# A change to a kernel

A Trainium2 kernel in raw Bass. Each change is traced through the code before it is run; then its result is given, and at the end why.

## The inputs

From the reference program:

~~~python
D_MODEL = 1024
BATCH = 1
SEQ = 512
DEPTH = 1
HEAD_DIM = 64
ATTN_WIDTH = D_MODEL // 2
N_ATTN_HEADS = ATTN_WIDTH // HEAD_DIM
N_KV_HEADS = 2
KV_WIDTH = N_KV_HEADS * HEAD_DIM
WINDOW = 128
BLOCK = 128
ROPE_THETA = 500000.0
ROTARY_DIM = HEAD_DIM // 4
POOL_WINDOWS = (2, 4, 8, 16)
N_POOL_GROUPS = len(POOL_WINDOWS)
POOL_WIDTH = D_MODEL // 2
POOL_GROUP_WIDTH = POOL_WIDTH // N_POOL_GROUPS
MIX_WIDTH = ATTN_WIDTH + POOL_WIDTH
IN_WIDTH = ATTN_WIDTH + 2 * KV_WIDTH + POOL_WIDTH
D_FF = 2816
EPS = 1e-6
DEPTH_2 = 2
CHUNK = 64
ROPE_THETA_2 = 10000.0
A_Q_HEADS = (D_MODEL // 2) // HEAD_DIM
A_KV_HEADS = A_Q_HEADS // 4
A_WINDOW = 128
A_PREV_CHUNKS = A_WINDOW // CHUNK
B_KEY_DIM = 128
B_VAL_DIM = 128
B_HEADS = (D_MODEL // 2) // B_VAL_DIM
B_BLOCK = 32
C_HEADS = D_MODEL // HEAD_DIM
C_PREV_CHUNKS = 8
REL_CLIP = 128
CONV_WIDTH = 3
A_Q_DIM = A_Q_HEADS * HEAD_DIM
A_KV_DIM = A_KV_HEADS * HEAD_DIM
B_QK_DIM = B_HEADS * B_KEY_DIM
B_V_DIM = B_HEADS * B_VAL_DIM
def setup_inputs(seed=0):
    out = dict(first_inputs(seed))
    for name, value in second_inputs(seed + 1).items():
        if name != "x":
            out[name + "_2"] = value
    return out
def setup_inputs(seed=0):
    import zlib
    import numpy as np
    out = dict(_drawn_inputs(seed))
    spreads = {}
    factors = {'sink_logits': 64.0, 'even_sinks_2': 64.0, 'hgrn_norm_w_2': 7.749, 'ffn_conv_b_2': 3.335}
    for name, (base, spread) in spreads.items():
        noise = np.random.default_rng([zlib.crc32(name.encode()), seed]).standard_normal(out[name].shape)
        drawn = base * np.exp(spread * noise) if base else spread * noise
        out[name] = jnp.asarray(drawn.astype(out[name].dtype))
    for name, factor in factors.items():
        out[name] = (out[name] * factor).astype(out[name].dtype)
    return out
~~~

## The kernel

This version passes the check below. Parts that the changes do not touch are left out, as marked.

~~~python
import concourse.bass as bass
import numpy as np
from concourse import mybir
from contextlib import ExitStack
F32 = mybir.dt.float32
F32R = mybir.dt.float32r
U32 = mybir.dt.uint32
ALU = mybir.AluOpType
ACT = mybir.ActivationFunctionType
P = 128
T = 512
D = 1024
KD = D // P
# ... lines 14 to 24 left out
PAIR = 2 * KD * P
# ... lines 26 to 42 left out
class Stage:
    def __init__(self, name, kind, pairs, groups, evac, first=0, lead=0):
        self.name, self.kind, self.pairs, self.groups, self.evac = name, kind, pairs, groups, evac
        self.first, self.lead = first, lead
        self.woven = evac in ("stream", "split", "weave", "weave_add", "weave_hold")
    def tile_ends(self):
# ... lines 49 to 51 left out
        return [self.lead + KD * (j + 1) for j in range(self.groups)] if self.woven else []
STAGES = [
# ... lines 54 to 58 left out
    Stage("in3", "in", 12, 16, "stream", lead=64), Stage("out3", "in", KD // 2, 2 * KD, "split", first=4),
# ... lines 60 to 64 left out
    _s.q0, _s.g0, _s.p0 = _q, _g, _p
# ... lines 66 to 93 left out
    if step < 2 * KD or step >= 2 * KD * pairs or step % 4:
        return None
    return first.q0 + step // (2 * KD) + 1, step % (2 * KD) // 4
PIECED = [p[0] for a, b in WOVEN for g in range(2 * KD * (BY[a].pairs + BY[b].pairs))
# ... lines 98 to 104 stand in the diff
        eng.wait_ge(sem, count)
def chunk(t, m, width=T):
    if isinstance(m, int):
        return t[:, m * width:(m + 1) * width]
    return t[:, bass.ds(m * width, width)]
def column(t, c):
    return t[:, c:c + 1] if isinstance(c, int) else t[:, bass.ds(c, 1)]
def repeat(eng, n, body, first=0, last=0):
# ... lines 113 to 124 left out
def build(nc, x_t, vecs, weights, mixer_consts, pool_tab, small_consts, pool_w, sinks, rel_bias, out_t, scratch, skew, stop=None):
# ... lines 126 to 128 left out
    with ExitStack() as ctx:
        base = nc.sbuf_base
        place = [(base + 31) // 32 * 32]
        ROOM = T * 4
        def at(name, shape, dt, offset):
            return nc.alloc_sbuf_tensor_at(name, shape, dt, offset=offset)
        def new(name, words, dt=F32):
            t = at(name, [P, words], dt, place[0])
            place[0] += (words * 4 + 31) // 32 * 32
            return t
        def sem(name):
            return ctx.enter_context(nc.semaphore(name))
        act_at = place[0]
        act = new("act", 2 * KF * T, F32R)
        x_at = place[0]
        x_split = new("x_split", 2 * KD * T, F32R)
        h = new("h", KD * T)
        raw = new("raw", 2 * PAIR)
        w_hi = new("w_hi", 2 * PAIR, F32R)
# ... lines 148 to 153 stand in the diff
        sq = new("sq", 2 * T)
        ssum = new("ssum", T)
        rstd = new("rstd", T)
        vec = new("vec", NVEC)
# ... lines 158 to 160 left out
        arena_words = (place[0] - base + 3) // 4
        ctx.enter_context(nc.sbuf_tensor("arena", [P, arena_words], F32))
        ident, mean_d, mean_head = small[:, 0:P], small[:, P:2 * P], small[:, 2 * P:3 * P]
        proj = at("proj", [P, 24 * T], F32, act_at)
        mconst = at("mconst", [P, 3 * T], F32, act_at + 24 * ROOM)
# ... lines 166 to 170 left out
        squares = at("squares", [P, KD * T], F32, act_at)
        open_hi = at("open_hi", [P, PAIR], F32R, act_at + 8 * ROOM)
        open_lo = at("open_lo", [P, PAIR], F32R, act_at + 12 * ROOM)
        y = at("y", [P, KD * T], F32, x_at)
        up_at = lambda n, words, k: at(n, [P, words], F32, act_at + k * ROOM)
        pool_at = act_at + 14 * ROOM
        pw = at("pw", [P, 4 * P], F32, pool_at)
        ptab = at("ptab", [P, 4 * TAIL], F32, pool_at + ROOM)
        csum = at("csum", [P, T + 1 + 2 * PAD], F32, pool_at + 6 * ROOM)
        pool_e = at("pool_e", [P, T + 1], F32, pool_at + 8 * ROOM)
        PLACE = [list(range(10)), [0, 1, 2, 3, 20, 21, 22, 23, 4, 16, 5, 17, 6, 18, 7, 19, 0, 8, 9, 1, 10, 11]]
        g_vtok = [up_at("g_vtok0", T, 10), up_at("g_vtok1", T, 2)]
        g_swap = [up_at("g_swap0", T, 11), up_at("g_swap1", T, 3)]
        g_exps = [up_at("g_exps0", 4 * T, 16), up_at("g_exps1", 4 * T, 12)]
        g_turned = [[up_at("g_turned00", 2 * T, 12), up_at("g_turned01", 2 * T, 20)],
                    [up_at("g_turned10", 2 * T, 4), up_at("g_turned11", 2 * T, 6)]]
        hf, hv, hq, hg = (proj[:, k * T:(k + 4) * T] for k in (0, 4, 16, 20))
# ... lines 188 to 194 stand in the diff
        biases = up_at("biases", 4 * T, 22)
        mask3 = up_at("mask3", P, 26)
        ps = ctx.enter_context(nc.psum_tensor("ps", [P, 8 * T], F32))
        bank = lambda b, n=1: ps[:, b * T:(b + n) * T]
        STATS_BANK, WARM_BANK = 4, 7
        SCORE_BANK, TURN_BANK = 4, 6
# ... lines 201 to 220 left out
        evacuated = sem("evacuated")
# ... lines 222 to 249 left out
        csum_done = sem("csum_done")
        csum_used = sem("csum_used")
        pool_diff = sem("pool_diff")
# ... lines 253 to 258 stand in the diff
        w_max = sem("w_max")
        w_probs = sem("w_probs")
        w_normed = sem("w_normed")
        w_turned = sem("w_turned")
# ... lines 263 to 315 left out
        def pool_gpsimd(eng):
            for g, w in enumerate(POOL_WINDOWS):
# ... lines 318 to 322 left out
                eng.tensor_tensor(pool_e[:, :], csum[:, PAD + half:PAD + half + T + 1], csum[:, PAD - half:PAD - half + T + 1],
                                  ALU.subtract).then_inc(csum_used, 1)
                eng.wait_ge(csum_used, g + 1)
                eng.tensor_tensor(pool_e[:, :], pool_e[:, :], ptab[:, g * TAIL:g * TAIL + T + 1], ALU.mult).then_inc(pool_step, 1)
                eng.wait_ge(pool_step, 2 * g + 1)
                eng.tensor_tensor(gated[:, :], pool_e[:, 0:T], pool_e[:, 1:T + 1], ALU.add).then_inc(pool_step, 1)
                eng.wait_ge(pool_step, 2 * g + 2)
                eng.tensor_tensor(own, gated[:, :], own, ALU.subtract).then_inc(pool_diff, 1)
        def skewed(hd):
            return skew[hd, 0:5 * P * P].rearrange("(p w) -> p w", w=5 * P)[:, P - 1:P - 1 + T]
        def bias_gpsimd(eng):
            for hd in range(16):
# ... lines 335 to 338 left out
                if hd >= 4:
                    eng.wait_ge(w_max, 8 * (hd // 2 - 1))
                eng.dma_start(own, skewed(hd)).then_inc(bias_landed[hd % 2], 16)
                eng.wait_ge(bias_landed[hd % 2], 16 * (hd // 2 + 1))
# ... lines 343 to 348 stand in the diff
                i, k = divmod(g - 1, st.first)
                return i, k, k == st.first - 1
            i, k = divmod(g - 1 - st.first * KD, KD - st.first)
            return KD + i, st.first + k, k == KD - st.first - 1
# ... lines 353 to 358 left out
        PARTS = ((0, 1), (2,), (3,))
        NPARTS = len(PARTS)
        STEPS = KD * NPARTS
        def blocks_of(u):
            c, s = divmod(u, NPARTS)
            own, at_ = [], 0
            for n in PARTS[s]:
                own.append((n, at_, (n + 1) * P))
                at_ += (n + 1) * P
            return c, s, own, at_
        def rows_up_to(u):
            c, s = divmod(u, NPARTS)
            return 2 * (NB * c + PARTS[s][0])
        def pair_bank(c):
            return bank(1 + c % 2 * 2)
        def weigh_at(u, hh):
            return chunk(weigh, u % 2 * 2 + hh)
        def turned_at(u):
            return turned[:, u % 2 * 2 * T:(u % 2 + 1) * 2 * T].rearrange("p (a t) -> p a t", a=2)
        def row_col(u, hh=0, n=1):
# ... lines 379 to 385 stand in the diff
                pe.wait_ge(w_normed, u + 1)
                if u >= 1:
                    pe.wait_ge(w_copied, u)
                for hh in range(2):
# ... lines 390 to 411 stand in the diff
                pe.wait_ge(w_copied, u + 1)
                if s == 0 and c >= 2:
                    pe.wait_ge(w_mix, c - 1)
                for n, at_, w in own:
                    for j in range(n + 1):
                        for hh in range(2):
                            vc = (c // 4 * NB + j) * T + c % 4 * P + 64 * hh
                            ins = pe.matmul(pair_bank(c)[64 * hh:64 * hh + 64, n * P:(n + 1) * P], v_tok[:, vc:vc + 64],
                                            turned_at(u)[:, hh, at_ + j * P:at_ + (j + 1) * P], start=j == 0, stop=j == n)
                ins.then_inc(w_weighed, 1)
        def slot_act(eng, i):
            u = i - 2
            if 0 <= u < STEPS:
                w = blocks_of(u)[3]
                eng.wait_ge(w_turned, u + 1)
# ... lines 427 to 429 left out
                eng.activation(turned_at(u)[:, :, 0:w], both[:, :, 0:w], ACT.Copy).then_inc(w_copied, 1)
            c, s = divmod(i - 6, NPARTS)
            if s == 0 and 0 <= c < KD:
                eng.wait_ge(w_weighed, NPARTS * (c + 1))
                eng.activation(chunk(mix_hi, c), pair_bank(c), ACT.Copy).then_inc(w_mix_hi, 1)
            if 0 <= i < STEPS:
                c, s, own, _ = blocks_of(i)
                for part, (n, at_, w) in enumerate(own):
                    for hh in range(2):
                        eng.wait_ge(w_max, rows_up_to(i) + 2 * part + hh + 1)
# ... lines 440 to 445 stand in the diff
                c, s, own, _ = blocks_of(u)
                rows = 2 * len(own)
                eng.wait_ge(w_probs, rows_up_to(u) + rows)
                link(eng.reciprocal(INV[:, part_col(u, n=rows)], ROW[:, part_col(u, n=rows)]))
                for part, (n, at_, w) in enumerate(own):
                    for hh in range(2):
                        p = weigh_at(u, hh)[:, at_:at_ + w]
                        ins = eng.tensor_scalar(p, p, INV[:, part_col(u, part, hh)], None, ALU.mult)
                ins.then_inc(w_normed, 1)
            if 0 <= i < STEPS:
                c, s, own, _ = blocks_of(i)
                eng.wait_ge(w_scores, i + 1)
                for part, (n, at_, w) in enumerate(own):
                    for hh in range(2):
                        if s == 0 and part == 0:
# ... lines 461 to 467 stand in the diff
            if s == 0 and 0 <= c < KD:
                eng.wait_ge(w_mix_hi, c + 1)
                eng.tensor_tensor(chunk(mix_lo, c), pair_bank(c), chunk(mix_hi, c).bitcast(F32), ALU.subtract).then_inc(w_mix, 1)
        GPARTS = (((0,), (1,), (2,), (3,)), ((0, 1), (2,), (3,)))
        GSTEPS = [4 * len(p) for p in GPARTS]
        def grouped_blocks(a, u):
            c, s = divmod(u, len(GPARTS[a]))
            own, at_, keys = [], 0, 0
            for n in GPARTS[a][s]:
                lo, hi = max(0, n - ATTENTIONS[a]["back"]), min(NB - 1, n + ATTENTIONS[a]["ahead"])
                own.append((n, lo, hi, at_, (hi - lo + 1) * P))
                at_ += (hi - lo + 1) * P + 1
# ... lines 480 to 484 left out
        def grouped_col(u, part=0, hh=0, n=1):
            return slice(4 * (u % 4) + 2 * part + hh, 4 * (u % 4) + 2 * part + hh + n)
# ... lines 487 to 496 left out
        def grouped_pe(pe, a, i):
            u0 = a * GSTEPS[0]
            u = i - 2
            if 0 <= u < GSTEPS[a]:
                c, s, own, _ = grouped_blocks(a, u)
# ... lines 502 to 504 left out
                for hh in range(2):
                    to = 0
                    for n, lo, hi, at_, w in own:
                        for j in range(hi - lo + 1):
                            ins = pe.transpose(bank(TURN_BANK + hh)[:, to:to + P], exps_at(a, u, hh)[:, at_ + j * P:at_ + (j + 1) * P], ident)
                            to += P
                ins.then_inc(g_turned_ps, 1)
            if 0 <= i < GSTEPS[a]:
                c, s, own, _ = grouped_blocks(a, i)
# ... lines 514 to 519 left out
                for n, lo, hi, at_, w in own:
                    for hh in range(2):
                        rows = slice(64 * hh, 64 * hh + 64)
                        keys = tile_at(a, KEYS[a]) if hh == c // 2 else g_swap[a]
                        ins = pe.matmul(bank(SCORE_BANK + hh)[:, to:to + w], tile_at(a, ROPED[a][1 + c])[rows, n * P:(n + 1) * P],
                                        keys[rows, lo * P:(hi + 1) * P], start=True, stop=True)
# ... lines 526 to 528 left out
            if 0 <= u < GSTEPS[a]:
                c, s, own, _ = grouped_blocks(a, u)
# ... lines 531 to 536 left out
                for n, lo, hi, at_, w in own:
# ... lines 538 to 547 left out
        def grouped_act(eng, a, i):
            u0 = a * GSTEPS[0]
            u = i - 2
            if 0 <= u < GSTEPS[a]:
# ... lines 552 to 556 left out
                eng.activation(g_turned_at(a, u)[:, :, 0:w], both[:, :, 0:w], ACT.Copy).then_inc(g_copied, 1)
            c = mixed_at(a, i)
            if c is not None:
                eng.wait_ge(g_weighed, u0 + len(GPARTS[a]) * (c + 1))
                eng.activation(chunk(mix_hi, c), pair_bank(c), ACT.Copy).then_inc(mix_hi_ready, 1)
            if 0 <= i < GSTEPS[a]:
                c, s, own, _ = grouped_blocks(a, i)
                for part, (n, lo, hi, at_, w) in enumerate(own):
                    for hh in range(2):
                        eng.wait_ge(g_max, grouped_rows(a, i) + 2 * part + hh + 1)
                        p = exps_at(a, i, hh)[:, at_:at_ + w + 1]
                        eng.activation(p, p, ACT.Exp, bias=NEG[:, grouped_col(i, part, hh)], scale=-1.0,
                                       accum_out=ROW[:, grouped_col(i, part, hh)]).then_inc(g_exped, 1)
        def grouped_dve(eng, a, i, link):
            u0 = a * GSTEPS[0]
            u = i - 1
            if 0 <= u < GSTEPS[a]:
                c, s, own, _ = grouped_blocks(a, u)
                rows = 2 * len(own)
                eng.wait_ge(g_exped, grouped_rows(a, u) + rows)
                link(eng.reciprocal(INV[:, grouped_col(u, n=rows)], ROW[:, grouped_col(u, n=rows)]))
                for part, (n, lo, hi, at_, w) in enumerate(own):
                    for hh in range(2):
                        p = exps_at(a, u, hh)[:, at_:at_ + w]
                        ins = eng.tensor_scalar(p, p, INV[:, grouped_col(u, part, hh)], None, ALU.mult)
                ins.then_inc(g_normed, 1)
            if 0 <= i < GSTEPS[a]:
                c, s, own, _ = grouped_blocks(a, i)
                eng.wait_ge(g_scores, u0 + i + 1)
                to = 0
                for part, (n, lo, hi, at_, w) in enumerate(own):
                    for hh in range(2):
                        k = 8 * a + 2 * c + hh
                        eng.tensor_copy(exps_at(a, i, hh)[:, at_ + w:at_ + w + 1], neg_sink[:, k:k + 1])
                        eng.tensor_tensor_reduce(out=exps_at(a, i, hh)[:, at_:at_ + w], in0=bank(SCORE_BANK + hh)[:, to:to + w],
                                                 in1=key_bias(n, lo, hi - lo + 1), scale=-0.125, scalar=neg_sink[:, k:k + 1],
                                                 op0=ALU.add, op1=ALU.min, accum_out=NEG[:, grouped_col(i, part, hh)]).then_inc(g_max, 1)
                    to += w
            c = mixed_at(a, i)
            if c is not None:
                eng.wait_ge(mix_hi_ready, KD * a + 4 + c + 1)
                eng.tensor_tensor(chunk(mix_lo, c), pair_bank(c), chunk(mix_hi, c).bitcast(F32), ALU.subtract).then_inc(mix_ready, 1)
# ... lines 599 to 604 left out
        def rope_dve(eng, a, j):
# ... lines 606 to 610 left out
            eng.tensor_tensor(prod[:, :], bank(2 * ((st.g0 + j) % 2)), sin, ALU.mult).then_inc(g_rope_read, 1)
            eng.tensor_tensor(up[:, :], tile_at(a, j), cos, ALU.mult).then_inc(rope_cos, 1)
# ... lines 613 to 625 left out
        def hgrn_pe(pe, g):
# ... lines 627 to 642 left out
            if 0 <= hd < 4 and e == 14:
# ... lines 644 to 646 left out
                for b in range(NHB - 1):
                    n, r = divmod(b, 4)
                    w = slice(hd * T + n * P, hd * T + (n + 1) * P)
                    rows = slice(32 * r, 32 * r + 32)
# ... lines 651 to 683 left out
        def hgrn_act(eng, g):
# ... lines 685 to 705 left out
            if 0 <= hd < 4 and e == 7:
                eng.wait_ge(hg_tp, 2 * hd + 1)
                eng.activation(chunk(hf, hd), bank(O_BANK), ACT.Copy).then_inc(hg_tb, 1)
            if 0 <= hd < 4 and e == 13:
                eng.wait_ge(hg_tp, 2 * hd + 2)
                eng.activation(chunk(hv, hd), bank(O_BANK), ACT.Copy).then_inc(hg_ta, 1)
# ... lines 712 to 722 left out
            if 0 <= hd < 4 and e == 15:
                eng.wait_ge(hg_gated, hd + 1)
                eng.activation(chunk(mix_hi, 4 + hd), chunk(hg, hd), ACT.Copy).then_inc(mix_hi_ready, 1)
        def hgrn_begin_dve(eng, link):
# ... lines 727 to 730 left out
            eng.tensor_tensor(lb_m[:, 4:8], lb1, lb_s[:, 0:4], ALU.subtract).then_inc(lb_ready, 1)
# ... lines 732 to 735 left out
        def hgrn_dve(eng, g, link):
# ... lines 737 to 743 left out
            if g == 38:
# ... lines 745 to 749 left out
                eng.tensor_scalar(hk[:, :], hf, -1.0, 1.0, ALU.mult, ALU.add).then_inc(hg_f, 1)
# ... lines 751 to 757 left out
            if g == 57:
                eng.wait_ge(hg_cum, 1)
                cum = hc[:, :].rearrange("p (b l) -> p b l", l=HGRN_BLOCK)
                eng.tensor_tensor(hf.rearrange("p (b l) -> p b l", l=HGRN_BLOCK),
                                  cum[:, :, HGRN_BLOCK - 1:HGRN_BLOCK].to_broadcast([P, 4 * NHB, HGRN_BLOCK]), cum,
                                  ALU.subtract).then_inc(hg_diff, 1)
            if g == 66:
                eng.wait_ge(hg_exp, 2)
                eng.tensor_copy(decay, he[:, HGRN_BLOCK - 1::HGRN_BLOCK])
                eng.tensor_tensor(hf, hk[:, :], hf, ALU.mult).then_inc(hg_kend, 1)
# ... lines 768 to 770 left out
            for hd in range(4):
                at_ = 64 + 2 * KD * hd
                if g in (at_ + 15, at_ + 17):
# ... lines 774 to 777 left out
                    for b in range(8) if g == at_ + 15 else range(8, NHB - 1):
# ... lines 779 to 783 left out
                        else:
                            eng.wait_ge(hg_state, (NHB - 1) * hd + b)
                            eng.scalar_tensor_tensor(to, state[hd % 2][:, state_col(b)], decay[:, NHB * hd + b:NHB * hd + b + 1], add,
                                                     ALU.mult, ALU.add).then_inc(hg_state, 1)
            hd, e = divmod(g - 80, 2 * KD)
            if 0 <= hd < 4 and e == 0:
                eng.wait_ge(evacuated, BY["in2"].g0 + 2 * hd + 10)
                eng.tensor_tensor(chunk(hq, hd), chunk(hq, hd), chunk(he, hd), ALU.mult).then_inc(hg_q, 1)
# ... lines 792 to 800 left out
            if 0 <= hd < 4 and e == 11:
# ... lines 802 to 805 left out
                eng.tensor_tensor(o_norm[:, :].rearrange("p (n v) -> p n v", v=P), bank(O_BANK).rearrange("p (n v) -> p n v", v=P),
                                  h_inv[:, :, None].to_broadcast([P, NB, P]), ALU.mult).then_inc(hg_on, 1)
            if 0 <= hd < 4 and e == 14:
                eng.wait_ge(hg_turned, hd + 1)
                eng.wait_ge(hg_sig, 2)
                eng.scalar_tensor_tensor(chunk(hg, hd), bank(S_BANK), column(vec, COL["hgrn_norm_w_2"] + hd), chunk(hg, hd),
                                         ALU.mult, ALU.mult).then_inc(hg_gated, 1)
# ... lines 813 to 854 left out
        def _(sp):
# ... lines 856 to 902 left out
        def _(pe):
# ... lines 904 to 1043 left out
            def value_product(st, pair, kk, n):
                q, k, first = st.q0 + pair, 4 * (pair % 2) + kk, 2 * ((st.g0 + 1) % 2)
                b = ((6, 7, 2 - first, 3 - first), (first, first + 1, 5, 6))[pair // 2][n]
                at_ = q % 2 * PAIR + kk * T
                return product(b, chunk(x_split, k)[:, n * P:(n + 1) * P], chunk(x_split, KD + k)[:, n * P:(n + 1) * P],
                               w_hi[:, at_:at_ + T], w_lo[:, at_:at_ + T], k == 0, k == KD - 1)
            def values_pe(st):
# ... lines 1051 to 1069 left out
                for pair in range(1, 4):
                    for kk in range(4):
                        for n in range(NB):
# ... lines 1073 to 1081 left out
                            if pair == 2 and kk == 0 and n == NB - 1:
                                pe.wait_ge(w_v_done, 1)
# ... lines 1084 to 1104 left out
            def stream_pe(pe, st):
                values_pe(st)
                for g in range(st.lead + 1, IN3_STEPS + 1):
# ... lines 1108 to 1111 left out
                    if k == 0 and j < 2:
                        pe.wait_ge(w_v_done, (3, 5)[j])
# ... lines 1114 to 1287 left out
        def round_weights(eng, q, i, per):
# ... lines 1289 to 1293 left out
            eng.activation(w_hi[:, w], raw[:, w], ACT.Copy).then_inc(hi_rounded, 1)
        def round_piece(eng, piece):
            if piece:
# ... lines 1297 to 1301 left out
                eng.activation(w_hi[:, w], raw[:, w], ACT.Copy).then_inc(hi_piece, 1)
# ... lines 1303 to 1310 left out
        def rest_weights(eng, q, i, per):
# ... lines 1312 to 1315 left out
            eng.tensor_tensor(w_lo[:, w], raw[:, w], w_hi[:, w].bitcast(F32), ALU.subtract).then_inc(lo_rounded, 1)
# ... lines 1317 to 1332 left out
        def round_x(eng, n, m, col):
            eng.activation(chunk(x_split, m), chunk(h, m), ACT.Copy, scale=column(vec, col + m)).then_inc(x_hi_ready, 1)
        def rest_x(eng, n, m, col):
            wait(eng, x_hi_ready, KD * n + m + 1)
            eng.scalar_tensor_tensor(chunk(x_split, KD + m), chunk(h, m), column(vec, col + m),
                                     chunk(x_split, m).bitcast(F32), ALU.mult, ALU.subtract).then_inc(x_ready, 1)
        @block.scalar
        def _(eng):
# ... lines 1341 to 1371 left out
            def break_out_act(st, bar):
                q = st.q0 + st.pairs
                for m in range(KD):
                    if m < 3:
                        round_piece(eng, (q - 1, m + 1))
                    elif m < 7:
                        if m == 3:
                            eng.wait_ge(raw_landed[q % 2], 16 * (q // 2 + 1))
                        eng.activation(open_piece(open_hi, m - 3), k_piece(raw, q, m - 3), ACT.Copy)\
# ... lines 1381 to 1388 left out
            def next_weights_piece(st, q, p):
# ... lines 1390 to 1392 left out
                eng.activation(next_piece(w_hi, st, q + 1, p), next_piece(raw, st, q + 1, p), ACT.Copy)\
# ... lines 1394 to 1429 left out
            def break_act(st, bar):
# ... lines 1431 to 1433 left out
                for part in range(2):
                    eng.activation(last_part(w_hi, q - 1, part), last_part(raw, q - 1, part), ACT.Copy)\
                        .then_inc(hi_rounded if part else last_hi, 1)
# ... lines 1437 to 1439 left out
                if not ends:
                    eng.wait_ge(raw_landed[q % 2], 16 * (q // 2 + 1))
                    eng.activation(tile_half(w_hi, q, 1), tile_half(raw, q, 1), ACT.Copy).then_inc(tile1_hi, 1)
# ... lines 1443 to 1449 left out
                eng.activation(tile_half(w_hi, q, 0), tile_half(raw, q, 0), ACT.Copy).then_inc(hi_rounded, 1)
                chunks_act(st, bar, q)
            eng.wait_ge(vec_landed, 16)
            eng.activation(tiny[:, 250:251], vec[:, 0:1], ACT.Copy)
            for j in range(X_LOADS):
                last = j == X_LOADS - 1
                eng.wait_ge(raw_landed[0] if last else first_landed[j], 16)
                eng.activation(first_piece(w_hi, j), first_piece(raw, j), ACT.Copy).then_inc(hi_rounded if last else first_hi, 1)
# ... lines 1458 to 1463 left out
            for st in stages:
                if st.name in IN:
                    a = IN.index(st.name)
                    end = KD * st.groups
                    for g in range(1, end + 1):
                        if g == (7, 26)[a]:
                            root(st.stat)
                        if a == 0 and g in (25, 33, 41, 49):
                            p = (g - 25) // KD
                            eng.wait_ge(pool_ps, p + 1)
                            eng.activation(chunk(mix_hi, 4 + p), bank(4 + p), ACT.Copy, scale=column(vec, COL["pool_scale"] + p))\
# ... lines 1475 to 1482 left out
                        if g == end - 14:
                            eng.wait_ge(g_v_ps, a + 1)
                            eng.activation(g_vtok[a][:, :], pair_bank(0), ACT.Copy).then_inc(g_v_done, 1)
# ... lines 1486 to 1488 left out
                if st.name in OUT:
                    a = OUT.index(st.name)
                    for g in range(1, KD * KD // (2 if a else 1) + 1):
# ... lines 1492 to 1495 left out
                        i, _, end = split_block(st, g)
# ... lines 1497 to 1503 left out
                    continue
                if st.name == "in3":
                    for g in range(1, IN3_STEPS + 1):
# ... lines 1507 to 1512 stand in the diff
                            fh, n = g // 61, (g - 29) % NB
                            if n == NB - 1:
                                eng.wait_ge(pair_done, st.q0 + 2 * fh + 2)
                            else:
                                eng.wait_ge(w_v_ps, 3 * fh + n + 1)
                            eng.wait_ge(inv_ready, st.stat + 1)
                            first = 2 * ((st.g0 + 1) % 2)
                            b = ((6, 7, 2 - first, 3 - first), (first, first + 1, 5, 6))[fh][n]
# ... lines 1521 to 1526 stand in the diff
                        round_piece(eng, pieces_at(IN3, OUT3, IN3_STEPS + g))
                    break_out_act(st, BARRIERS[st.name])
                    continue
# ... lines 1530 to 1544 left out
                def pair_step(i, s, per, st=st, f0=f0):
                    f = s + 2 * i
                    if st.evac in ("silu", "conv"):
                        next_weights(i, s, per)
                        wait(eng, gate_ready, f0 + 1 + f)
                        eng.activation(gated[:, :], gate[:, :], ACT.Silu if st.evac == "silu" else ACT.Gelu)\
                            .then_inc(gated_ready, 1)
                    if st.evac in ("add", "hold"):
# ... lines 1553 to 1556 left out
                        for k, m in enumerate(ms):
# ... lines 1558 to 1565 left out
                    if st.evac in ("silu", "conv"):
                        wait_act(eng, prod_ready, f0 + 1 + f)
                        eng.activation(chunk(act, f), prod[:, :], ACT.Copy).then_inc(prod_hi, 1)
# ... lines 1569 to 1587 left out
        def _(eng):
# ... lines 1589 to 1597 left out
            def evacuate_half(st, hf):
# ... lines 1599 to 1604 left out
                if st.evac == "add":
                    to = half_chunk(h, KD - 1, hf)
                    ins = eng.scalar_tensor_tensor(to, own, st.factor, to, ALU.mult, ALU.add)
# ... lines 1608 to 1636 left out
            def scale_half(st, bar, m, hf):
# ... lines 1638 to 1643 left out
                if bar["kind"] == "final":
                    own = half_chunk(h, m, hf)
                    eng.scalar_tensor_tensor(own, own, column(vec, bar["col"] + m), inv_half(st, hf), ALU.mult, ALU.mult)\
# ... lines 1647 to 1659 left out
                eng.scalar_tensor_tensor(product_at[:, cols(hf)], half_chunk(y, m, hf), column(vec, bar["col"] + m),
                                         inv_half(st, hf), ALU.mult, ALU.mult).then_inc(scaled_ready if hf else a_scaled, 1)
# ... lines 1662 to 1735 left out
            def break_dve(st, bar):
                q, n = st.q0 + st.pairs, DOWNS.index(st.name)
                eng.wait_ge(last_hi, n + 1)
                eng.tensor_tensor(last_part(w_lo, q - 1, 0), last_part(raw, q - 1, 0), last_part(w_hi, q - 1, 0).bitcast(F32),
                                  ALU.subtract).then_inc(last_lo, 1)
                eng.wait_ge(pair_done, q - 2)
                own = bank(2 * ((st.g0 + KD - 2) % 2))
                if st.evac == "add":
                    to = chunk(h, KD - 2)
                    eng.scalar_tensor_tensor(to, own, st.factor, to, ALU.mult, ALU.add).then_inc(evacuated, 1)
# ... lines 1746 to 1748 left out
                eng.tensor_tensor(last_part(w_lo, q - 1, 1), last_part(raw, q - 1, 1), last_part(w_hi, q - 1, 1).bitcast(F32),
                                  ALU.subtract).then_inc(lo_rounded, 1)
# ... lines 1751 to 1766 left out
                for m in range(KD + 2):
                    if m < KD:
                        scale_half(st, bar, m, 0)
                    if m == 1:
                        eng.wait_ge(hi_rounded, whole_rounds(q))
                        eng.tensor_tensor(tile_half(w_lo, q, 0), tile_half(raw, q, 0), tile_half(w_hi, q, 0).bitcast(F32),
                                          ALU.subtract).then_inc(lo_rounded, 1)
# ... lines 1774 to 1785 left out
            for j in range(X_LOADS):
# ... lines 1787 to 1791 left out
                eng.tensor_tensor(first_piece(w_lo, j), first_piece(raw, j), first_piece(w_hi, j).bitcast(F32), ALU.subtract)\
# ... lines 1793 to 1797 left out
            for st in stages:
                if st.name in IN:
# ... lines 1800 to 1803 left out
                    for g in range(1, end + 1):
# ... lines 1805 to 1807 left out
                        if g == (8, 31)[a]:
                            if a == 0:
# ... lines 1810 to 1812 left out
                                link(eng.tensor_scalar(neg_sink, sink_col, -1.0, None, ALU.mult))
                                eng.memset(gate[:, :], 1.0)
# ... lines 1815 to 1817 left out
                            eng.tensor_copy(rstd[:, :], bank(STATS_BANK)).then_inc(rstd_ready, 1)
# ... lines 1819 to 1821 left out
                        if g % KD == 0 and (a == 0 or g >= 4 * KD):
                            for j in (0, 1, 2, 3) if a and g == 4 * KD else (g // KD - 1,):
                                wait_tile(eng, st, j)
                                b = {2: TURN_BANK, 3: TURN_BANK + 1, 4: 3}.get(j if a else 0, 2 * ((st.g0 + j) % 2))
                                eng.tensor_tensor(tile_at(a, j), bank(b), rstd[:, :], ALU.mult).then_inc(evacuated, 1)
# ... lines 1827 to 1830 left out
                        if a == 0 and g in (26, 34, 42, 50):
                            p = (g - 26) // KD
                            eng.wait_ge(mix_hi_ready, p + 1)
                            eng.scalar_tensor_tensor(chunk(mix_lo, 4 + p), bank(4 + p), column(vec, COL["pool_scale"] + p),
                                                     chunk(mix_hi, 4 + p).bitcast(F32), ALU.mult, ALU.subtract).then_inc(mix_ready, 1)
# ... lines 1836 to 1844 left out
                if st.name in OUT:
                    a = OUT.index(st.name)
                    link(eng.memset(ssum[:, :], 0.0))
                    for g in range(1, KD * KD // (2 if a else 1) + 1):
                        grouped_dve(eng, a, slot_at(a, KD * INS[a].groups + g), link)
                        i, _, end = split_block(st, g)
                        m = i % KD
                        if end:
# ... lines 1853 to 1856 left out
                            else:
                                if i >= KD:
                                    eng.wait_ge(evacuated, st.g0 + m + 1)
                                eng.scalar_tensor_tensor(chunk(h, m), own, st.factor, chunk(h, m), ALU.mult, ALU.add).then_inc(evacuated, 1)
# ... lines 1861 to 1875 left out
                if st.name == "in3":
                    for g in range(1, IN3_STEPS + 1):
                        if g in SLOTS:
                            slot_dve(eng, SLOTS[g], link)
# ... lines 1880 to 1882 left out
                        if g == 31:
                            eng.wait_ge(spread, st.stat + 1)
                            eng.tensor_copy(rstd[:, :], bank(STATS_BANK)).then_inc(rstd_ready, 1)
                            eng.wait_ge(rstd_ready, 6)
# ... lines 1887 to 1900 stand in the diff
                            eng.tensor_copy(chunk(y, i), bank(2 * ((st.g0 + i) % 2))).then_inc(evacuated, 1)
                        rest_piece(eng, pieces_at(IN3, OUT3, IN3_STEPS + g - 2))
                    break_out_dve(st, BARRIERS[st.name])
                    continue
                if st.kind == "in" and st.evac in ("silu", "conv", "project"):
                    rest_weights(eng, st.q0 + 2, 0, 0)
                    inverse(st.stat)
                    eng.tensor_copy(rstd[:, :], bank(STATS_BANK)).then_inc(rstd_ready, 1)
# ... lines 1909 to 1925 left out
                def pair_step(i, s, per, st=st, f0=f0, conv0=conv0, layer=layer):
# ... lines 1927 to 1931 left out
                    if st.evac in ("silu", "conv"):
                        wait(eng, pair_done, done)
                        if st.evac == "silu":
                            eng.tensor_tensor(gate[:, :], bank(b), rstd[:, :], ALU.mult).then_inc(gate_ready, 1)
                            eng.tensor_tensor(up[:, :], bank(b + 1), rstd[:, :], ALU.mult).then_inc(evacuated, 1)
                        else:
                            eng.tensor_tensor(shifted[:, 2:], bank(b), rstd[:, :], ALU.mult).then_inc(u_ready, 1)
                            eng.tensor_tensor(up[:, :], bank(b + 1), rstd[:, :], ALU.mult).then_inc(evacuated, 1)
# ... lines 1940 to 1943 left out
                            eng.tensor_scalar(prod[:, :], shifted[:, 2:], tap[2], cb, ALU.mult, ALU.add)\
                                .then_inc(conv_a, 1)
                            wait(eng, conv_a, conv0 + 1 + f)
                            eng.scalar_tensor_tensor(gate[:, :], shifted[:, 1:T + 1], tap[1], prod[:, :], ALU.mult, ALU.add)\
                                .then_inc(conv_b, 1)
                            wait(eng, conv_b, conv0 + 1 + f)
                            eng.scalar_tensor_tensor(gate[:, :], shifted[:, 0:T], tap[0], gate[:, :], ALU.mult, ALU.add)\
# ... lines 1951 to 1954 left out
                        eng.tensor_tensor(prod[:, :], gated[:, :], up[:, :], ALU.mult).then_inc(prod_ready, 1)
                    elif st.evac == "project":
# ... lines 1957 to 1959 left out
                        eng.tensor_tensor(out, both, rstd[:, None, :].to_broadcast([P, 2, T]), ALU.mult)\
                            .then_inc(evacuated, 1)
                    elif st.kind == "in" or s % 2:
                        wait_act(eng, pair_done, done)
                        ms = [2 * s + 4 * i, 2 * s + 1 + 4 * i] if st.kind == "in" else [s // 2 + 2 * i]
                        for k, m in enumerate(ms):
                            if st.evac == "add":
                                ins = eng.scalar_tensor_tensor(chunk(h, m), bank(b + k), st.factor, chunk(h, m), ALU.mult, ALU.add)
# ... lines 1968 to 1970 left out
                        for k, m in enumerate(ms):
# ... lines 1972 to 1976 left out
                    if st.evac in ("silu", "conv"):
                        wait(eng, prod_hi, f0 + 1 + f)
                        eng.tensor_tensor(chunk(act, KF + f), prod[:, :], chunk(act, f).bitcast(F32), ALU.subtract)\
# ... lines 1980 to 1999 left out
        def _(eng):
# ... lines 2001 to 2011 left out
            for st in stages:
# ... lines 2013 to 2025 left out
                if st.name in HALVED and BARRIERS[st.name]["kind"] == "post":
                    bar, n = BARRIERS[st.name], HALVED.index(st.name)
                    tail = bar["x_index"] is None
                    for hf in range(2):
                        for m in (0, 1, 3, 4, 6, 7) if tail else range(KD):
# ... lines 2031 to 2036 left out
                            eng.tensor_tensor(own, own, (gate, gated)[m % (3 if tail else 2)][:, cols(hf)], ALU.add).then_inc(done, 1)
# ... lines 2038 to 2137 left out
~~~

## The check

Each version is built for the chip and then run in the instruction-level simulator with its race detector on. The run must end, and the outputs must be finite and agree with the reference within bounds. A version can fail by a data race, a semaphore race, a deadlock, NaN or inf, wrong values, a read of memory that it has not written, or a refusal by the build. The simulator fills memory that was never written with NaN and refuses most reads of bytes that still belong to an earlier tile.

## Change 1, to the kernel above

~~~diff
--- before.py
+++ after.py
@@ -98,7 +98,7 @@
           for p in [pieces_at(BY[a], BY[b], g)] if p and p[1] == 0]
 def whole_rounds(q):
     return q + 1 - sum(p <= q for p in PIECED)
-SLOTS = {84 + 16 * i // 3 if i < 21 else 196 + 28 * (i - 21) // 6: i for i in range(28)}
+SLOTS = {86 + 16 * i // 3 if i < 21 else 198 + 26 * (i - 21) // 6: i for i in range(28)}
 ATTENTIONS = [dict(back=1, ahead=1), dict(back=1, ahead=0)]
 def wait(eng, sem, count):
     if not isinstance(count, int) or count > 0:
@@ -148,6 +148,7 @@
         w_lo = new("w_lo", 2 * PAIR, F32R)
         gate = new("gate", T)
         gated = new("gated", T)
+        up_ring_at = place[0]
         up = new("up", T)
         prod = new("prod", T)
         shifted = new("shifted", T + 2)
@@ -188,7 +189,9 @@
         hk, he, hc = up_at("hk", 4 * T, 4), up_at("he", 4 * T, 8), up_at("hc", 4 * T, 12)
         state = [up_at("state0", 4 * T, 28), up_at("state1", 4 * T, 36)]
         s_t, reset, o_norm, o_sq = sq, gated, gate, prod
-        ring = up_at("ring", 6 * T, 0)
+        up_ring = at("up_ring", [P, T], F32R, up_ring_at)
+        ring_hi = [act[:, k * T:(k + 1) * T] for k in range(4)]
+        ring_lo = [act[:, 4 * T:5 * T], act[:, 5 * T:6 * T], act[:, 27 * T:28 * T], up_ring[:, :]]
         v_tok = up_at("v_tok", 8 * T, 6)
         weigh = up_at("weigh", 4 * T, 14)
         turned = up_at("turned", 4 * T, 18)
@@ -253,6 +256,9 @@
         pool_ps = sem("pool_ps")
         bias_landed = [sem(f"bias_landed{k}") for k in range(2)]
         part_done = sem("part_done")
+        qk_hi = sem("qk_hi")
+        q_lo = sem("q_lo")
+        k_lo = sem("k_lo")
         w_v_ps = sem("w_v_ps")
         w_v_done = sem("w_v_done")
         w_scores = sem("w_scores")
@@ -343,6 +349,8 @@
                 eng.tensor_scalar(own, own, 8.0, None, ALU.mult).then_inc(bias_scaled, 1)
                 eng.wait_ge(bias_scaled, hd + 1)
                 eng.tensor_tensor(own[:, 3 * P:T], own[:, 3 * P:T], mask3[:, :], ALU.add).then_inc(bias_ready, 1)
+                if hd % 2:
+                    query_rest(eng, hd // 2)
         IN3, OUT3 = BY["in3"], BY["out3"]
         def split_block(st, g):
             if g <= st.first * KD:
@@ -379,7 +387,29 @@
             return slice(2 * (u % 4) + hh, 2 * (u % 4) + hh + n)
         def part_col(u, part=0, hh=0, n=1):
             return slice(4 * (u % 4) + 2 * part + hh, 4 * (u % 4) + 2 * part + hh + n)
+        def score_at(part):
+            return 2 * P * part
+        def scaled_at(j):
+            return (gate, gated)[j % 2][:, :]
         def slot_pe(pe, i):
+            if 0 <= i < STEPS:
+                c, s, own, _ = blocks_of(i)
+                if i == 0:
+                    pe.wait_ge(w_v_done, KD)
+                if s == 0:
+                    pe.wait_ge(q_lo, c + 1)
+                    pe.wait_ge(k_lo, c + 1)
+                if i >= 1:
+                    pe.wait_ge(w_max, rows_up_to(i))
+                q, k = 2 * c % 4, (2 * c + 1) % 4
+                for part, (n, _, w) in enumerate(own):
+                    at_, w = score_at(part), max(w, 2 * P)
+                    for p, (own_q, own_k) in enumerate(((ring_hi[q], ring_hi[k]), (ring_hi[q], ring_lo[k]), (ring_lo[q], ring_hi[k]))):
+                        for hh in range(2):
+                            rows = slice(64 * hh, 64 * hh + 64)
+                            ins = pe.matmul(bank(SCORE_BANK + hh)[:, at_:at_ + w], own_q[rows, n * P:(n + 1) * P], own_k[rows, 0:w],
+                                            start=p == 0, stop=p == 2)
+                ins.then_inc(w_scores, 1)
             u = i - 2
             if 0 <= u < STEPS:
                 w = blocks_of(u)[3]
@@ -390,22 +420,6 @@
                     for j in range(w // P):
                         ins = pe.transpose(bank(TURN_BANK + hh)[:, j * P:(j + 1) * P], weigh_at(u, hh)[:, j * P:(j + 1) * P], ident)
                 ins.then_inc(w_turned, 1)
-            if 0 <= i < STEPS:
-                c, s, own, _ = blocks_of(i)
-                if i == 0:
-                    pe.wait_ge(w_v_done, KD)
-                if s == 0:
-                    pe.wait_ge(evacuated, IN3.g0 + 2 * c + 2)
-                if i >= 1:
-                    pe.wait_ge(w_max, rows_up_to(i))
-                ks = (2 * c + 1) % 6 * T
-                for n, at_, w in own:
-                    qs = 2 * c % 6 * T + n * P
-                    for hh in range(2):
-                        rows = slice(64 * hh, 64 * hh + 64)
-                        ins = pe.matmul(bank(SCORE_BANK + hh)[:, at_:at_ + w], ring[rows, qs:qs + P], ring[rows, ks:ks + w],
-                                        start=True, stop=True)
-                ins.then_inc(w_scores, 1)
             u = i - 3
             if 0 <= u < STEPS:
                 c, s, own, _ = blocks_of(u)
@@ -440,6 +454,19 @@
                         eng.activation(weigh_at(i, hh)[:, at_:at_ + w], weigh_at(i, hh)[:, at_:at_ + w], ACT.Exp,
                                        bias=NEG[:, part_col(i, part, hh)], scale=-1.0,
                                        accum_out=ROW[:, part_col(i, part, hh)]).then_inc(w_probs, 1)
+        def scaled_hi(eng, j):
+            eng.wait_ge(evacuated, IN3.g0 + j + 1)
+            if j >= 4:
+                eng.wait_ge(w_scores, NPARTS * (j // 2 - 1))
+            eng.activation(ring_hi[j % 4], scaled_at(j), ACT.Copy).then_inc(qk_hi, 1)
+        def key_rest(eng, c):
+            j = 2 * c + 1
+            eng.wait_ge(qk_hi, j + 1)
+            eng.tensor_tensor(ring_lo[j % 4], scaled_at(j), ring_hi[j % 4].bitcast(F32), ALU.subtract).then_inc(k_lo, 1)
+        def query_rest(eng, c):
+            j = 2 * c
+            eng.wait_ge(qk_hi, j + 1)
+            eng.tensor_tensor(ring_lo[j % 4], scaled_at(j), ring_hi[j % 4].bitcast(F32), ALU.subtract).then_inc(q_lo, 1)
         def slot_dve(eng, i, link):
             u = i - 1
             if 0 <= u < STEPS:
@@ -461,7 +488,8 @@
                             eng.wait_ge(bias_ready, 2 * c + hh + 1)
                         off = (NB - 1 - n) * P
                         bias = chunk(biases, c % 2 * 2 + hh)
-                        eng.tensor_tensor_reduce(out=weigh_at(i, hh)[:, at_:at_ + w], in0=bank(SCORE_BANK + hh)[:, at_:at_ + w],
+                        eng.tensor_tensor_reduce(out=weigh_at(i, hh)[:, at_:at_ + w],
+                                                 in0=bank(SCORE_BANK + hh)[:, score_at(part):score_at(part) + w],
                                                  in1=bias[:, off:off + w], scale=-0.125, scalar=3e38, op0=ALU.add, op1=ALU.min,
                                                  accum_out=NEG[:, part_col(i, part, hh)]).then_inc(w_max, 1)
             c, s = divmod(i - 6, NPARTS)
@@ -1507,6 +1535,8 @@
                         if g in SLOTS:
                             slot_act(eng, SLOTS[g])
                         round_piece(eng, pieces_at(IN3, OUT3, g))
+                        if g > st.lead + KD and g % KD == 1:
+                            scaled_hi(eng, (g - st.lead) // KD - 1)
                         if g == 26:
                             root(st.stat)
                         if 29 <= g <= 32 or 61 <= g <= 64:
@@ -1521,6 +1551,7 @@
                             eng.activation(chunk(v_tok, NB * fh + n), bank(b), ACT.Copy, scale=inv4[:, n:n + 1]).then_inc(w_v_done, 1)
                     continue
                 if st.name == "out3":
+                    scaled_hi(eng, 2 * KD - 1)
                     for g in range(1, KD * KD // 2 + 1):
                         if IN3_STEPS + g in SLOTS:
                             slot_act(eng, SLOTS[IN3_STEPS + g])
@@ -1887,14 +1918,20 @@
                         if g % KD == 0 and g > st.lead:
                             j = (g - st.lead) // KD - 1
                             wait_tile(eng, st, j)
-                            eng.tensor_tensor(chunk(ring, j % 6), bank(2 * ((st.g0 + j) % 2)), rstd[:, :], ALU.mult).then_inc(evacuated, 1)
+                            if j >= 2 and j % 2 == 0:
+                                eng.wait_ge(q_lo, j // 2)
+                            eng.tensor_tensor(scaled_at(j), bank(2 * ((st.g0 + j) % 2)), rstd[:, :], ALU.mult).then_inc(evacuated, 1)
                         rest_piece(eng, pieces_at(IN3, OUT3, g - 2))
+                        if g > st.lead + KD and g % (2 * KD) == 2:
+                            key_rest(eng, (g - st.lead) // (2 * KD) - 1)
                     continue
                 if st.name == "out3":
                     link(eng.memset(ssum[:, :], 0.0))
                     for g in range(1, KD * KD // 2 + 1):
                         if IN3_STEPS + g in SLOTS:
                             slot_dve(eng, SLOTS[IN3_STEPS + g], link)
+                        if g == 2:
+                            key_rest(eng, KD - 1)
                         i, _, end = split_block(st, g)
                         if end:
                             wait_tile(eng, st, i)
~~~

### Trace

1. The hunks, in diff order:
- `SLOTS`: slot i for i < 21 moves to step 86 + 16i//3; later ones go to 198 + 26(i-21)//6.
- `up_ring_at`: records the offset of `up`.
- `ring` (act words 0..6T, F32) goes. In come `ring_hi` (0..4T), `ring_lo` (4T, 5T, 27T, and `up` as F32R).
- New semaphores `qk_hi`, `q_lo`, `k_lo`.
- `bias_gpsimd`: `query_rest` after each odd head.
- `score_at`, `scaled_at` (gate/gated). `slot_pe`: scores move ahead of the transposes and become three F32R products, padded to 256 columns.
- `scaled_hi` (ACT), `key_rest` (DVE), `query_rest` (GpSimd).
- `slot_dve`: reads scores at `score_at(part)`.
- The ACT and DVE loops of in3 and out3 call the new helpers; the evacuation writes `scaled_at(j)` after a `q_lo` wait.

2. Slots. i=0 gives 86, i=1 gives 91, i=2 gives 96, i=3 gives 102, i=20 gives 192, i=21 gives 198, i=27 gives 224. in3 ends at 64+128=192 and out3's loop at 192+32=224, so all 28 values are distinct and reached. Slot 27 handles mix chunk (27-6)/3=7. Complete.

3. Space. v_tok is 6..14, weigh 14..18, turned 18..22, biases 22..26, and mask3 takes P words from 26T. Chunk 27 lies past mask3 and before `state0` at 28. The placement of mix_hi/mix_lo is in left-out lines; no printed tensor of this phase lies on chunk 27. No space is added, as `up_ring` aliases `up`.

4. Helper trips. DVE evacuates j at g=72+8j. ACT `scaled_hi` fires at g=73, 81, ..., 185, giving (g-64)//8-1 = 0..14, and j=15 opens out3. `key_rest` fires at g=82 (18//16-1=0), 98 (1), ..., 178 (6), and c=7 at out3 g=2. `query_rest` runs for c=0..7. Every ring entry is written before its reader: PE waits `q_lo` and `k_lo` at c+1.

5. Reuse of gate/gated. At j=2 DVE waits `q_lo` 1, which follows GpSimd's read of gate; that read waited `qk_hi` 1, so ACT has also read it. At j=3 DVE's own `key_rest` for j=1 came earlier at g=82 and waited `qk_hi` 2, and DVE's wait for `w_scores` 1 in slot 0 at g=86 covers its read of gated, since PE waited `k_lo` 1 before those scores. At j=14 `q_lo` 7 is needed, and it is given by c=6. Ordered.

6. Reuse of the rings. j=4 overwrites `ring_hi[0]` after `w_scores` 3, when c=0's three steps are done. j=15 waits 3*(7-1)=18, through c=5. The lo writers wait `qk_hi` j+1 and inherit that order. Closed.

7. Can this deadlock? `q_lo` c+1 needs heads 2c and 2c+1, whose wait is `w_max` 8(c-1), met by slot 3c-4. For c=2 that is 8, from slots 0..2 (g=96), before PE's slot 6 at 118 and DVE's j=6 at 120. For c=7 it is 48, from slot 17 (g=176), before slot 21 at 198. `key_rest(7)` at 194 also precedes 198. No cycle is seen.

8. Score layout. Step s=0 has n=0 with w=128 padded to 256 at 0, and n=1 with w=256 at 256. s=1 is 384 at 0 and s=2 is 512. Each stays within one bank. n=1's start clears bits only after n=0's three products have ended in that bank, so no accumulation is lost. The two row halves write different banks, 4 and 5. DVE reads at `score_at(part)` with its true width, which matches. PE's rewrite waits `w_max` rows_up_to(i).

9. Legality. The low halves are differences written as F32R by DVE and GpSimd, and the GpSimd one touches only SBUF. The printed code shows DVE doing this for `w_lo`; for GpSimd writing F32R the Trainium skill does not say. A small doubt remains.

10. The moved score block: what did its old position order? `weigh_at(u, hh)` is `chunk(weigh, u % 2 * 2 + hh)`, two buffers, so step i writes the buffer of step i-2. The old PE slot i issued the transposes of u=i-2, reading `weigh_at(i-2)`, then the scores of i, ending in `ins.then_inc(w_scores, 1)`. The Trainium skill's TensorE page has matmuls start and complete in program order, so `w_scores` = i+1 then implied that those transposes were finished. DVE's `eng.wait_ge(w_scores, i + 1)` therefore guarded both the scores and the buffer.

11. Run the new order at i=2. PE slot 2 issues scores of step 2, which raise `w_scores` to 3. Only afterwards come the wait `w_normed` 1 and the transposes reading `weigh_at(0)`, chunks 0 and 1. DVE slot 2 normalises u=1, waits `w_scores` 3, then `tensor_tensor_reduce(out=weigh_at(2, hh)...)` writes chunks 0 and 1. Nothing in that wait covers the transposes.

12. Does another DVE wait cover them? Normalising u=1 waits `w_probs` through step 1, from ACT slot 1. ACT slot 1 has u=-1 for its copy, so it waits on no `w_turned`. `bias_ready` is waited only at s=0 and comes from GpSimd. The `w_mix_hi` wait comes after the reduce. Nothing orders the write after the read.

13. A middle trip, i=10: DVE writes `weigh_at(10)`, the buffer of step 8. The latest `w_turned` reached through ACT slot 9 (u=7) is 8, meaning transposes through step 7. Step 8's transposes are issued in PE slot 10 after its scores. Through heads: `bias_ready` leads back to older `w_max`, also no help. The last trip, i=23, against the transposes of 21, is open in the same way. The fault holds at every step from 2 to 23.

14. Could the reverse order hold, with transposes always before the write? At i=2 PE has `w_normed` 1 already met, so the two run side by side: PE reads chunks 0 and 1 while DVE, released by the same scores, overwrites them. This is a true unordered write after read in SBUF, and the values at stake are probabilities about to be transposed.

15. Weighing: rings, padding, counts and slots hold, and GpSimd's F32R write is a minor build doubt. The moved scores drop the only edge protecting `weigh`. The race detector is expected to report PE's transpose read of `weigh` against DVE's reduce write, first at slot 2, on any schedule. Forecast: a data race.

Verdict before the run: it fails with a data race (chance of passing: 4 in 100).

### Result

The version failed with a data race.

~~~text
RaceCondition: Single-core race (core 0)
WRITE(weigh_94) without proper synchronization with prior op READ(weigh_94) which is PE instruction #7194, but this WRITE is only synchronized with PE instructions through #7193.
Prior Instruction I-5432 :  PE Matmult wait:S[w_normed]>=1 out=[dt.float32@ps_set+3072:[[4096, 128], [1, 128]]] in=[dt.float32@small_64_set:[[384, 128], [1, 128]], dt.float32@weigh_94_set:[[2048, 128], [1, 128]]] start_tensor_calc=True stop_tensor_calc=True is_transpose=True tile_size=(128, 128) tile_position=(0, 0) 
Current Instruction I-11471 : DVE TENSOR_TENSOR_REDUCE_ADD_MIN wait:S[w_scores]>=3 out=[dt.float32@weigh_94_set:[[2048, 128], [1, 512]], dt.float32@tiny_66_set+8:[[256, 128], [1, 1]]] in=[dt.float32@ps_set+2048:[[4096, 128], [1, 512]], dt.float32@biases_96_set:[[2048, 128], [1, 512]], 300000000000000000000000000000000000000, -0.125] isa_opcode=174 verify=True op_name=TENSOR_TENSOR_REDUCE_ADD_MIN rd1_en=True subdim=0 shape=CustomDveShape.TTSS imm2=0.0 row=1 perf_max=0 stateful=False 
~~~

## Trying a fix

Steps 10 to 13 found this. In the message, PE instruction #7194 is the `w_normed` >= 1 transpose reading `weigh_94`; DVE's step 2 write waits only `w_scores` >= 3, which covers PE through #7193. The repair must make DVE wait for `w_turned` i - 1, keeping the new score order.

~~~diff
--- before.py
+++ after.py
@@ -483,4 +483,6 @@
                 c, s, own, _ = blocks_of(i)
                 eng.wait_ge(w_scores, i + 1)
+                if i >= 2:
+                    eng.wait_ge(w_turned, i - 1)
                 for part, (n, at_, w) in enumerate(own):
                     for hh in range(2):
~~~

Step i - 2 raises `w_turned` to i - 1, so every reduce from slot 2 to 23 follows the reads of its buffer. Those transposes need `w_normed` i - 1 and `w_copied` i - 2, both produced by slot i - 1 of DVE and ACT, so no cycle appears. ACT's in-place Exp follows through `w_max`. What remains is a hidden second fault, chiefly the owner of chunk 27, `up` or `gate` in left-out lines; that risk is modest. Chance of passing: 86 in 100.

The patched version passed the check.

The patched version passed, so the run confirms the added order and shows none of the forecast's second faults; it was not run on a chip. The patch cures the fault, keeps the whole change, and gives up only the overlap of DVE's reduce with the transposes of i - 2. The sentence that the repair "must make DVE wait for `w_turned` i - 1" is too strong: raising `w_scores` after those transposes, or having DVE wait for `w_copied` i - 1, would also order the write.

## Why change 1 failed

The rule is that a buffer may be rewritten only once its last reader has finished, and a semaphore vouches only for work up to the instruction that raises it. Matmuls complete in program order, as step 10 has it. Before the change `w_scores` was raised after the transposes, so one wait protected both the scores and the two `weigh` buffers. A chip could transpose overwritten probabilities (not run): the Trainium skill's architecture page calls unsynchronised access by two engines a real hazard.

The trace in hindsight. Steps 10 and 11 decided it, and step 12 checked the other waits. Recounts hold: slot 2 at 96, `rows_up_to(2)` = 6, `w_turned` 8 at i=10. Step 3 rested on left-out lines for `mix_hi` and `mix_lo`. The patched version passes with the rings, padded scores and `query_rest` unchanged, which settles the doubts of steps 3, 7 and 9 for build and simulator, not for a chip.

To carry over. When a block that raises a semaphore moves ahead of other work on the same engine, list every buffer that waiters on that semaphore reuse, and check whether the old position also vouched for reads that now come after the increment.
